# Rescheduling the expert loop and the end-of-round tail of a fused MoE kernel across TensorE, VectorE and ScalarE

A Trainium2 kernel in raw Bass, reviewed for correctness before it was run.

## The reference

~~~python
import math
import jax, jax.numpy as jnp
from jax import lax
import numpy as np
D_MODEL = 1024
BATCH = 1
SEQ = 256
DEPTH = 1
MEM_LEN = 256
POOL_WINDOWS = (2, 4, 8, 16)
N_POOL_GROUPS = 4
D_POOL = D_MODEL
POOL_GROUP = D_POOL // N_POOL_GROUPS
D_LRU = D_MODEL
N_LRU_HEADS = 4
LRU_BLOCK = D_LRU // N_LRU_HEADS
CONV_WIDTH = 4
RG_C = 8.0
N_XATTN_HEADS = 4
XATTN_HEAD_DIM = D_MODEL // N_XATTN_HEADS
N_EXPERTS = 32
TOP_K = 4
D_EXPERT = D_MODEL
SWIGLU_LIMIT = 7.0
SWIGLU_ALPHA = 1.702
EXPERT_BLOCK = 256
RMS_EPS = 1e-6
OFF_POOL = 0
OFF_LRU_X = OFF_POOL + D_POOL
OFF_LRU_Y = OFF_LRU_X + D_LRU
OFF_GATE_A = OFF_LRU_Y + D_LRU
OFF_GATE_B = OFF_GATE_A + D_MODEL
D_IN_TOTAL = OFF_GATE_B + D_MODEL
kernel_name = "hybrid_pool_rglru_xattn_moe"
def rms_norm(x, g):
    xf = x.astype(jnp.float32)
    y = xf * lax.rsqrt(jnp.mean(xf * xf, axis=-1, keepdims=True) + RMS_EPS)
    return (y * g.astype(jnp.float32)).astype(x.dtype)
def pool_mixer(u, w_group, scale):
    B_, S_, _ = u.shape
    uf = u.astype(jnp.float32)
    cs0 = jnp.pad(jnp.cumsum(uf, axis=1), ((0, 0), (1, 0), (0, 0)))
    t = jnp.arange(S_)
    outs = []
    for gi, w in enumerate(POOL_WINDOWS):
        lo, hi = gi * POOL_GROUP, (gi + 1) * POOL_GROUP
        c = cs0[:, :, lo:hi]
        lagged = jnp.pad(c[:, :S_ - w + 1], ((0, 0), (w - 1, 0), (0, 0)))
        cnt = jnp.minimum(t + 1, w).astype(jnp.float32)[None, :, None]
        outs.append((c[:, 1:] - lagged) / cnt - uf[:, :, lo:hi])
    p = jnp.stack(outs, axis=2).astype(u.dtype)
    p = jnp.einsum('bsgi,gij->bsgj', p, w_group).reshape(B_, S_, D_POOL)
    return p * scale
def causal_depthwise_conv(u, conv_w, conv_b):
    C = u.shape[-1]
    out = lax.conv_general_dilated(
        u, conv_w[:, None, :].astype(u.dtype), window_strides=(1,),
        padding=[(CONV_WIDTH - 1, 0)], dimension_numbers=('NWC', 'WIO', 'NWC'),
        feature_group_count=C)
    return out + conv_b
def rg_lru(xr, w_a, b_a, w_x, b_x, lam):
    B_, S_, C = xr.shape
    xh = xr.reshape(B_, S_, N_LRU_HEADS, LRU_BLOCK)
    r = jax.nn.sigmoid(jnp.einsum('bshi,hij->bshj', xh, w_a).reshape(B_, S_, C) + b_a).astype(jnp.float32)
    i = jax.nn.sigmoid(jnp.einsum('bshi,hij->bshj', xh, w_x).reshape(B_, S_, C) + b_x).astype(jnp.float32)
    log_a = RG_C * r * jax.nn.log_sigmoid(lam.astype(jnp.float32))
    a = jnp.exp(log_a)
    mult = jnp.sqrt(jnp.maximum(1.0 - jnp.exp(2.0 * log_a), 0.0))
    mult = jnp.where((jnp.arange(S_) == 0)[None, :, None], 1.0, mult)
    b = mult * i * xr.astype(jnp.float32)
    def combine(left, right):
        a1, b1 = left
        a2, b2 = right
        return a1 * a2, a2 * b1 + b2
    _, hs = lax.associative_scan(combine, (a, b), axis=1)
    return hs.astype(xr.dtype)
def hybrid_mixer(h, w_in, w_pool_group, pool_scale, w_pool_proj, conv_w, conv_b,
                 lru_w_a, lru_b_a, lru_w_x, lru_b_x, lru_lambda, w_lru_proj, w_mix_out):
    z = h @ w_in
    u_pool = z[..., OFF_POOL:OFF_LRU_X]
    u_lru = z[..., OFF_LRU_X:OFF_LRU_Y]
    u_gelu = z[..., OFF_LRU_Y:OFF_GATE_A]
    g_a = z[..., OFF_GATE_A:OFF_GATE_B]
    g_b = z[..., OFF_GATE_B:D_IN_TOTAL]
    y_a = pool_mixer(u_pool, w_pool_group, pool_scale) @ w_pool_proj
    xr = causal_depthwise_conv(u_lru, conv_w, conv_b)
    hr = rg_lru(xr, lru_w_a, lru_b_a, lru_w_x, lru_b_x, lru_lambda)
    y_b = (hr * jax.nn.gelu(u_gelu)) @ w_lru_proj
    m = jax.nn.sigmoid(g_a) * y_a + jax.nn.sigmoid(g_b) * y_b
    return m @ w_mix_out
def cross_attention(hq, memn, w_q, w_kv, w_o):
    B_, S_, _ = hq.shape
    M = memn.shape[1]
    q = (hq @ w_q).reshape(B_, S_, N_XATTN_HEADS, XATTN_HEAD_DIM)
    kv = (memn @ w_kv).reshape(B_, M, 2, N_XATTN_HEADS, XATTN_HEAD_DIM)
    k, v = kv[:, :, 0], kv[:, :, 1]
    s = jnp.einsum('bqhd,bkhd->bhqk', q, k).astype(jnp.float32) * (XATTN_HEAD_DIM ** -0.5)
    p = jax.nn.softmax(s, axis=-1).astype(v.dtype)
    o = jnp.einsum('bhqk,bkhd->bqhd', p, v).reshape(B_, S_, D_MODEL)
    return o @ w_o
def clamped_swiglu(hgu):
    g, u = hgu[..., :D_EXPERT], hgu[..., D_EXPERT:]
    g = jnp.minimum(g, SWIGLU_LIMIT)
    u = jnp.clip(u, -SWIGLU_LIMIT, SWIGLU_LIMIT)
    return (u + 1.0) * (g * jax.nn.sigmoid(SWIGLU_ALPHA * g))
def moe(xn, w_router, b_router, w_gate_up, b_gate_up, w_down, b_down):
    T = xn.shape[0]
    A = T * TOP_K
    logits = (xn @ w_router + b_router).astype(jnp.float32)
    top_val, top_idx = lax.top_k(logits, TOP_K)
    gates = jax.nn.softmax(top_val, axis=-1)
    flat_e = top_idx.reshape(-1).astype(jnp.int32)
    flat_tok = jnp.arange(A, dtype=jnp.int32) // TOP_K
    flat_g = gates.reshape(-1)
    order = jnp.argsort(flat_e)
    s_e, s_tok, s_g = flat_e[order], flat_tok[order], flat_g[order]
    counts = jnp.bincount(flat_e, length=N_EXPERTS).astype(jnp.int32)
    padded = (counts + EXPERT_BLOCK - 1) // EXPERT_BLOCK * EXPERT_BLOCK
    start = jnp.cumsum(counts) - counts
    pend = jnp.cumsum(padded)
    pstart = pend - padded
    dest = pstart[s_e] + (jnp.arange(A, dtype=jnp.int32) - start[s_e])
    n_blocks = -(-(A + N_EXPERTS * (EXPERT_BLOCK - 1)) // EXPERT_BLOCK)
    P = n_blocks * EXPERT_BLOCK
    tok_buf = jnp.zeros((P,), jnp.int32).at[dest].set(s_tok)
    gate_buf = jnp.zeros((P,), xn.dtype).at[dest].set(s_g.astype(xn.dtype))
    block_start = jnp.arange(n_blocks, dtype=jnp.int32) * EXPERT_BLOCK
    block_e = jnp.minimum(jnp.searchsorted(pend, block_start, side='right'), N_EXPERTS - 1)
    def expert_block(args):
        tok, e = args
        xb = xn[tok]
        hact = clamped_swiglu(xb @ w_gate_up[e] + b_gate_up[e])
        return hact @ w_down[e] + b_down[e]
    out = lax.map(expert_block, (tok_buf.reshape(n_blocks, EXPERT_BLOCK), block_e))
    out = out.reshape(P, D_MODEL) * gate_buf[:, None]
    return jnp.zeros_like(xn).at[tok_buf].add(out)
def setup_inputs(seed: int = 0) -> dict:
    key = jax.random.key(seed)
    ks = jax.random.split(key, 32)
    def nrm(k, shape, fan_in):
        return jax.random.normal(k, shape, jnp.float32) * (fan_in ** -0.5)
    def gain(k, shape):
        return 1.0 + 0.05 * jax.random.normal(k, shape, jnp.float32)
    def small(k, shape):
        return 0.01 * jax.random.normal(k, shape, jnp.float32)
    L = DEPTH
    a_init = jax.random.uniform(ks[11], (L, D_LRU), jnp.float32, minval=0.9, maxval=0.999)
    s_init = a_init ** (1.0 / RG_C)
    lru_lambda = jnp.log(s_init) - jnp.log1p(-s_init)
    return {
        "x": jax.random.normal(ks[0], (BATCH, SEQ, D_MODEL), jnp.float32),
        "mem": jax.random.normal(ks[1], (BATCH, MEM_LEN, D_MODEL), jnp.float32),
        "norm_mix": gain(ks[2], (L, D_MODEL)),
        "w_in": nrm(ks[3], (L, D_MODEL, D_IN_TOTAL), D_MODEL),
        "w_pool_group": nrm(ks[4], (L, N_POOL_GROUPS, POOL_GROUP, POOL_GROUP), POOL_GROUP),
        "pool_scale": gain(ks[5], (L, D_POOL)),
        "w_pool_proj": nrm(ks[6], (L, D_POOL, D_MODEL), D_POOL),
        "conv_w": nrm(ks[7], (L, CONV_WIDTH, D_LRU), CONV_WIDTH),
        "conv_b": small(ks[8], (L, D_LRU)),
        "lru_w_a": nrm(ks[9], (L, N_LRU_HEADS, LRU_BLOCK, LRU_BLOCK), LRU_BLOCK),
        "lru_b_a": small(ks[10], (L, D_LRU)),
        "lru_w_x": nrm(ks[12], (L, N_LRU_HEADS, LRU_BLOCK, LRU_BLOCK), LRU_BLOCK),
        "lru_b_x": small(ks[13], (L, D_LRU)),
        "lru_lambda": lru_lambda,
        "w_lru_proj": nrm(ks[14], (L, D_LRU, D_MODEL), D_LRU),
        "w_mix_out": nrm(ks[15], (L, D_MODEL, D_MODEL), D_MODEL),
        "norm_xattn": gain(ks[16], (L, D_MODEL)),
        "norm_mem": gain(ks[17], (L, D_MODEL)),
        "w_q": nrm(ks[18], (L, D_MODEL, D_MODEL), D_MODEL),
        "w_kv": nrm(ks[19], (L, D_MODEL, 2 * D_MODEL), D_MODEL),
        "w_o": nrm(ks[20], (L, D_MODEL, D_MODEL), D_MODEL),
        "norm_moe": gain(ks[21], (L, D_MODEL)),
        "w_router": nrm(ks[22], (L, D_MODEL, N_EXPERTS), D_MODEL),
        "b_router": small(ks[23], (L, N_EXPERTS)),
        "w_gate_up": nrm(ks[24], (L, N_EXPERTS, D_MODEL, 2 * D_EXPERT), D_MODEL),
        "b_gate_up": small(ks[25], (L, N_EXPERTS, 2 * D_EXPERT)),
        "w_down": nrm(ks[26], (L, N_EXPERTS, D_EXPERT, D_MODEL), D_EXPERT),
        "b_down": small(ks[27], (L, N_EXPERTS, D_MODEL)),
        "norm_final": gain(ks[28], (D_MODEL,)),
    }
def reference(x, mem, norm_mix, w_in, w_pool_group, pool_scale, w_pool_proj, conv_w, conv_b,
              lru_w_a, lru_b_a, lru_w_x, lru_b_x, lru_lambda, w_lru_proj, w_mix_out,
              norm_xattn, norm_mem, w_q, w_kv, w_o, norm_moe, w_router, b_router,
              w_gate_up, b_gate_up, w_down, b_down, norm_final):
    B_, S_, D_ = x.shape
    for l in range(DEPTH):
        x = x + hybrid_mixer(rms_norm(x, norm_mix[l]), w_in[l], w_pool_group[l], pool_scale[l],
                             w_pool_proj[l], conv_w[l], conv_b[l], lru_w_a[l], lru_b_a[l],
                             lru_w_x[l], lru_b_x[l], lru_lambda[l], w_lru_proj[l], w_mix_out[l])
        memn = rms_norm(mem, norm_mem[l])
        x = x + cross_attention(rms_norm(x, norm_xattn[l]), memn, w_q[l], w_kv[l], w_o[l])
        xn = rms_norm(x, norm_moe[l]).reshape(B_ * S_, D_)
        x = x + moe(xn, w_router[l], b_router[l], w_gate_up[l], b_gate_up[l],
                    w_down[l], b_down[l]).reshape(B_, S_, D_)
    return rms_norm(x, norm_final)
_drawn_inputs = setup_inputs
def setup_inputs(seed=0):
    import zlib
    import numpy as np
    out = dict(_drawn_inputs(seed))
    spreads = {}
    factors = {'lru_b_a': 27.382, 'lru_b_x': 21.569, 'norm_xattn': 8.0, 'b_gate_up': 8.0, 'b_down': 8.0}
    for name, (base, spread) in spreads.items():
        noise = np.random.default_rng([zlib.crc32(name.encode()), seed]).standard_normal(out[name].shape)
        drawn = base * np.exp(spread * noise) if base else spread * noise
        out[name] = __import__('jax').numpy.asarray(drawn.astype(out[name].dtype))
    for name, factor in factors.items():
        out[name] = (out[name] * factor).astype(out[name].dtype)
    return out
~~~

## The kernel before

This version passed the check below.

Parts that the change does not touch are left out, as marked.

~~~python
from contextlib import ExitStack
import concourse.bass as bass
from concourse import mybir
F32 = mybir.dt.float32
F32R = mybir.dt.float32r
BF16 = mybir.dt.bfloat16
I32 = mybir.dt.int32
U32 = mybir.dt.uint32
ALU = mybir.AluOpType
ACT = mybir.ActivationFunctionType
AX = mybir.AxisListType
P = 128
D = 1024
KT = D // P
T = 256
TT = T // P
HEADS = 4
HD = D // HEADS
WINDOWS = (2, 4, 8, 16)
PAD = max(WINDOWS)
CONV = 4
EPS = 1e-6
EXPERTS = 32
TOPK = 4
LIMIT = 7.0
ALPHA = 1.702
CHUNK = 2048
BANK = 512
SLOTS = 64
ROUNDS = T // SLOTS
GU_CHUNKS = KT
DN_CHUNKS = KT // 2
PER_EXPERT = GU_CHUNKS + DN_CHUNKS
RAW = 6
SPL = 3
BLOCKS = EXPERTS + 1
DVE_COLS = 1280
COLS = ["norm_mix", "norm_mem", "norm_xattn", "norm_moe", "pool_scale", "conv_b", "lru_b_a", "lru_b_x",
        "lru_lambda", "conv_w"]
COL = {name: KT * i for i, name in enumerate(COLS)}
NCOL = KT * (len(COLS) - 1 + CONV)
CONST = {}
# ... lines 43 to 46 left out
NCONST = _at
DENSE = {}
# ... lines 49 to 53 left out
NDENSE = _at
PER_HEAD = ("ra", "rx", "grp")
SPLIT_CHUNKS = [n for n in range(NDENSE) if n not in [DENSE[name] for name in PER_HEAD]]
OPERANDS = ("mem", "h", "pool", "lru", "merged", "xn", "attn")
UNIT, EVAC = {}, []
# ... lines 59 to 65 left out
NUNIT = len(EVAC)
# ... lines 67 to 74 left out
TOKEN_MAJOR = ("v", "mix", "o")
# ... lines 76 to 90 left out
USED = dense_used()
def build(nc, x, mem, cols, consts, dense, bgu, b_router, w_router, norm_final, w_gate_up, w_down, b_down, out):
    ctx = ExitStack()
    sb = lambda name, shape, dt=F32: ctx.enter_context(nc.sbuf_tensor(name, shape, dt))
    sem = lambda name: ctx.enter_context(nc.semaphore(name))
    with ctx:
# ... lines 97 to 112 left out
        ps = ctx.enter_context(nc.psum_tensor("ps", [P, 8, BANK], F32))
# ... lines 114 to 136 left out
        gated = s5[:, 0:2 * D]
        x32, h32 = (s6[:, i * BANK:(i + 1) * BANK].rearrange("p (k c) -> p k c", c=SLOTS) for i in range(2))
        gate, up, sig, lin = (s8[:, BANK * i:BANK * (i + 1)].rearrange("p (k c) -> p k c", c=SLOTS) for i in range(4))
        y_rows = s7[:, 0:D]
        wone = s7[:, D:D + TT * P].rearrange("p (t two c) -> p t two c", t=TT, two=2)
        wturned = s7[:, D + TT * P:D + 2 * TT * P].rearrange("p (t q) -> p t q", t=TT)
        router_w = s9[:, 0:KT * EXPERTS].rearrange("p (k e) -> p k e", e=EXPERTS)
        router_b = s9[:, KT * EXPERTS:(KT + 1) * EXPERTS]
        bdown_sb = s9[0:EXPERTS, BANK:BANK + D]
        fin_g = s0[:, 0:D]
        router = sb("router", [P, 1000])
# ... lines 148 to 163 left out
        nround_i = sb("nround_i", [P, 1], I32)
        gT = sb("gT", [EXPERTS, T])
        loaded = [sem(f"loaded{i}") for i in range(RAW)]
        names = """in_x in_cst in_bgu in_router in_fin
# ... lines 168 to 170 left out
            gelu_arg gelu_sig yb_done m_done lam_done rowmax prob_done part_hi part_rest
            gate_in gate_exp picked gmat_done gT_turned gT_out bd_done bd_added low_cols_ready  route_done grec_done pool_seq
            onehot_ready sel_done x_ready xhi_ready xlo_ready whi_ready wlo_ready gated_out turned
            gate_biased up_biased gate_ready up_ready lin_ready sig_ready h_ready hhi_ready hlo_ready
            y_ready wone_ready wone_turned wturned_ready out_first out_done added fin_sq fin_root fin_rec result written""".split()
        S = {n: sem(n) for n in names}
        in_mem = [sem(f"in_mem{t}") for t in range(TT)]
        freed = {"dve": S["freed_dve"], "act": S["freed_act"], "lo": S["lo_done"]}
        block = ctx.enter_context(nc.Block())
        PER_ROUND = PER_EXPERT * EXPERTS
# ... lines 181 to 239 left out
        def _(pool):
# ... lines 241 to 248 left out
            pool.dma_start(router_b, b_router).then_inc(S["in_router"], 16)
            pool.dma_start(bdown_sb, b_down).then_inc(S["in_router"], 16)
            pool.wait_ge(S["part_hi"], 2)
            nc.gpsimd.tensor_tensor(rest_rows, rest_rows, xpart[1], ALU.subtract).then_inc(S["part_rest"], 1)
# ... lines 253 to 285 left out
        def _(act):
# ... lines 287 to 297 left out
            def units(name, n, fn):
                for j in range(n):
                    u = UNIT[name] + j
                    act.wait_ge(S["unit_done"], u + 1)
                    fn(j, ps[:, u % 8, :])
            two = lambda b: b.rearrange("p (k t) -> p k t", t=T)
            next_split = [0]
# ... lines 305 to 328 left out
            def evacuate(name, j, fn):
                u = UNIT[name] + j
                act.wait_ge(S["unit_done"], u + 1)
                fn(j, ps[:, u % 8, :])
            squares(0, mem_rows, rows(s9), lambda t: (in_mem[t], 16))
            weights_after("k", -3)
# ... lines 335 to 342 left out
            units("v", 4, lambda j, b: nc.scalar.activation(
                v_rows[:, j // 2, (j % 2) * BANK:(j % 2 + 1) * BANK], b, ACT.Copy).then_inc(S["freed_act"], 1))
            high_from_psum("xT", "norm_mix")
            weights_after("v", 3)
# ... lines 347 to 439 left out
                nc.scalar.activation(whi[:, place(i) % SPL, :], raw[:, place(i) % RAW, :], ACT.Copy)\
                    .then_inc(S["whi_ready"], 1)
            def x_high(r, e):
                act.wait_ge(S["x_ready"], r * BLOCKS + e + 1)
                nc.scalar.activation(xpair[:, :, 0:SLOTS], x32, ACT.Copy).then_inc(S["xhi_ready"], 1)
            def rows_out(r, e, i):
                act.wait_ge(S["chunk_used"], number(r, e, i))
                for b in range(4):
                    nc.scalar.activation(gated[:, b * BANK:(b + 1) * BANK], ps[:, b, :], ACT.Copy)\
                        .then_inc(S["gated_out"], 1)
            def rows_copied(r, e, chunks=PER_EXPERT):
                act.wait_ge(S["chunk_used"], number(r, e - 1, chunks))
                act.wait_ge(S["out_done"], r * BLOCKS + e)
                nc.scalar.activation(y_rows, ps[:, 4:6, :].rearrange("p b n -> p (b n)"), ACT.Copy)\
                    .then_inc(S["y_ready"], 1)
            def gate_sigmoid(count):
                act.wait_ge(S["gate_ready"], count)
                nc.scalar.activation(sig, gate, ACT.Sigmoid, scale=ALPHA).then_inc(S["sig_ready"], 1)
            def h_high(count):
                act.wait_ge(S["h_ready"], count)
                nc.scalar.activation(hpair[:, :, 0:SLOTS], h32, ACT.Copy).then_inc(S["hhi_ready"], 1)
            act.sem_inc(S["gated_out"], 4)
            n = needed_rounds(act)
            with act.Fori(0, n) as r:
                for i in range(DN_CHUNKS, PER_EXPERT):
                    if i == DN_CHUNKS + 2:
                        x_high(r, 0)
                    split(r, 0, i)
                rows_out(r, 0, PER_EXPERT)
                x_high(r, 1)
                with act.Fori(1, EXPERTS) as e:
                    done = r * EXPERTS + e
                    for i in range(PER_EXPERT):
                        if i == 2:
                            rows_copied(r, e)
                        if i == 5:
                            gate_sigmoid(done)
                        if i == 6:
                            h_high(done)
                        if i == 10:
                            rows_out(r, e, GU_CHUNKS)
                        if i == 11:
                            x_high(r, e + 1)
                        split(r, e, i)
                rows_copied(r, EXPERTS)
                for i in range(DN_CHUNKS):
                    split(r, EXPERTS, i)
                    if i == 1:
                        gate_sigmoid((r + 1) * EXPERTS)
                        h_high((r + 1) * EXPERTS)
                rows_copied(r, EXPERTS + 1, DN_CHUNKS)
            act.preload_act_table(ACT.Sqrt)
            for t in range(TT):
                act.wait_ge(S["added"], n * (2 * BLOCKS) + (1 + 2 + t - TT))
                nc.scalar.activation(rest_rows[:, t, :], res[:, t, :], ACT.Square,
                                     accum_out=ssum[:, 8 + t:9 + t]).then_inc(S["fin_sq"], 1)
                act.wait_ge(S["fin_sq"], t + 1)
                nc.scalar.activation(root[:, 8 + t:9 + t], ssum[:, 8 + t:9 + t], ACT.Sqrt, scale=1.0 / D,
                                     bias=EPS).then_inc(S["fin_root"], 1)
        @block.vector
        def _(dve):
            V = nc.vector
            seq = [0]
            def link(ins):
                seq[0] += 1
                ins.then_inc(S["dve_seq"], 1)
                dve.wait_ge(S["dve_seq"], seq[0])
            def units(name, n, fn):
                for j in range(n):
                    u = UNIT[name] + j
                    dve.wait_ge(S["unit_done"], u + 1)
                    fn(j, ps[:, u % 8, :])
            two = lambda b: b.rearrange("p (k t) -> p k t", t=T)
            def normalise(n, src, dst):
                dve.wait_ge(S["rooted"], n + 1)
                link(V.reciprocal(rstd[:, 2 * n:2 * n + 2], root[:, 2 * n:2 * n + 2]))
                for t in range(TT):
                    V.tensor_scalar(dst[:, t, :], src[:, t, :], rstd[:, 2 * n + t:2 * n + t + 1], None, ALU.mult)\
                        .then_inc(S["normed"], 1)
            def gained(dst, gain):
                def fn(j, b):
                    V.tensor_scalar(dst[:, 2 * j, :], b[:, 0:T], p_(gain, 2 * j), None, ALU.mult)\
                        .then_inc(S["dve_seq"], 1)
                    seq[0] += 1
                    V.tensor_scalar(dst[:, 2 * j + 1, :], b[:, T:2 * T], p_(gain, 2 * j + 1), None, ALU.mult)\
                        .then_inc(S["freed_dve"], 1)
                return fn
            def copied(dst):
                return lambda j, b: V.tensor_copy(dst[:, 2 * j:2 * j + 2, :], two(b)).then_inc(S["freed_dve"], 1)
            def low_from_psum(name, operand, gain):
                def fn(j, b):
                    dve.wait_ge(S["hi_done"], split_tiles(operand, 2 * j + 1))
                    for k in (2 * j, 2 * j + 1):
                        V.scalar_tensor_tensor(act_lo[:, k, :], b[:, (k % 2) * T:(k % 2 + 1) * T],
                                               p_(gain, k) if gain else 1.0, act_hi[:, k, :].bitcast(F32), ALU.mult,
# ... lines 535 to 644 left out
            def onto_residual(j, b):
                part = res[:, j // 2, (j % 2) * BANK:(j % 2 + 1) * BANK]
                V.tensor_tensor(part, part, b, ALU.add).then_inc(S["freed_dve"], 1)
            units("mix", 4, onto_residual)
# ... lines 649 to 672 left out
            bias = router_b.unsqueeze(1).broadcast_to([P, TT, EXPERTS])
            V.tensor_tensor(logit, ps[:, u % 8, 0:TT * EXPERTS].rearrange("p (t e) -> p t e", e=EXPERTS), bias, ALU.add)\
                .then_inc(S["freed_dve"], 1)
            dve.wait_ge(S["freed_dve"], evacuated(u)[1])
# ... lines 677 to 694 left out
            dve.wait_ge(S["unit_done"], u + 1)
            got = ps[:, u % 8, 0:3 * EXPERTS].rearrange("p (t e) -> p t e", e=EXPERTS)
            link(V.tensor_copy(rankp, got[:, 0:TT, :]))
            V.tensor_reduce(cntmax, got[:, TT, :], AX.X, ALU.max).then_inc(S["freed_dve"], 1)
# ... lines 699 to 717 left out
            def x_whole(r, e):
                dve.wait_ge(S["sel_done"], r * BLOCKS + e + 1)
                V.tensor_tensor(x32, ps[:, 6, :].rearrange("p (k c) -> p k c", c=SLOTS), gain,
                                ALU.mult).then_inc(S["x_ready"], 1)
            def x_low(r, e):
                dve.wait_ge(S["xhi_ready"], r * BLOCKS + e + 1)
                V.tensor_tensor(xpair[:, :, SLOTS:], x32, xpair[:, :, 0:SLOTS].bitcast(F32),
                                ALU.subtract).then_inc(S["xlo_ready"], 1)
            dve.wait_ge(S["in_bgu"], 16)
            def add_bias(r, e, count):
                dve.wait_ge(S["turned"], count)
                for n, (dst, name) in enumerate(((gate, "gate_biased"), (up, "up_biased"))):
                    b = bgu_sb[:, bass.ds(e, 1), KT * n:KT * (n + 1)].rearrange("p o k -> p (o k)").unsqueeze(2)
                    V.tensor_tensor(dst, ps[:, 6 + n, :].rearrange("p (k c) -> p k c", c=SLOTS),
                                    b.broadcast_to([P, KT, SLOTS]), ALU.add).then_inc(S[name], 1)
                dve.wait_ge(S["gate_biased"], count)
                V.tensor_scalar(gate, gate, LIMIT, None, ALU.min).then_inc(S["gate_ready"], 1)
            def swiglu(count):
                dve.wait_ge(S["up_biased"], count)
                V.tensor_scalar(up, up, LIMIT, -LIMIT, ALU.min, ALU.max).then_inc(S["up_ready"], 1)
# ... lines 738 to 743 left out
            def h_low(count):
                dve.wait_ge(S["hhi_ready"], count)
                V.tensor_tensor(hpair[:, :, SLOTS:], h32, hpair[:, :, 0:SLOTS].bitcast(F32),
                                ALU.subtract).then_inc(S["hlo_ready"], 1)
            def weighted_onehot(r, e):
                dve.wait_ge(S["gmat_done"], TT)
                dve.wait_ge(S["wone_turned"], r * BLOCKS + e)
                for t in range(TT):
                    V.tensor_scalar(wone[:, t, :, :],
                                    iota[:, bass.ds(r * SLOTS, SLOTS)].unsqueeze(1).broadcast_to([P, 2, SLOTS]),
                                    rank_or_no[:, t, bass.ds(e - 1, 1)], gmat[:, t, bass.ds(e - 1, 1)], ALU.is_equal,
                                    ALU.mult).then_inc(S["wone_ready"], 1)
            def onehot_turned(r, e, bank=4):
                dve.wait_ge(S["wone_turned"], r * BLOCKS + e + 1)
                dve.wait_ge(S["out_done"], r * BLOCKS + e)
                V.tensor_copy(wturned, ps[:, bank, 0:TT * P].rearrange("p (t q) -> p t q", t=TT))\
                    .then_inc(S["wturned_ready"], 1)
            def add_rows(r, e, t, bank=4):
                dve.wait_ge(S["out_done"] if t else S["out_first"], r * BLOCKS + e + t)
                dve.wait_ge(S["added"], 2 * (r * BLOCKS + e) + t)
                V.tensor_tensor(res[:, t, :], res[:, t, :],
                                ps[:, bank + 2 * t:bank + 2 + 2 * t, :].rearrange("p b n -> p (b n)"), ALU.add)\
                    .then_inc(S["added"], 1)
            dve.sem_inc(S["wone_turned"], 1)
            dve.sem_inc(S["out_done"], 1)
            dve.sem_inc(S["added"], 2)
            n = needed_rounds(dve)
            with dve.Fori(0, n) as r:
                select(r, 0)
                for i in range(DN_CHUNKS, PER_EXPERT):
                    if i == DN_CHUNKS + 2:
                        x_whole(r, 0)
                        x_low(r, 0)
                        dve.wait_ge(S["sel_done"], r * BLOCKS + 1)
                        select(r, 1)
                    split(r, 0, i)
                dve.wait_ge(S["chunk_used"], number(r, 0, PER_EXPERT))
                x_whole(r, 1)
                x_low(r, 1)
                with dve.Fori(1, EXPERTS) as e:
                    done = r * EXPERTS + e
                    for i in range(PER_EXPERT):
                        if i == 1:
                            weighted_onehot(r, e)
                        if i == 3:
                            add_bias(r, e - 1, done)
                        if i == 4:
                            onehot_turned(r, e)
                        if i == 5:
                            swiglu(done)
                        if i == 6:
                            h_low(done)
                        if i == 7:
                            add_rows(r, e, 0)
                            dve.wait_ge(S["sel_done"], r * BLOCKS + e + 1)
                            select(r, e + 1)
                        if i == 9:
                            add_rows(r, e, 1)
                        if i == 11:
                            dve.wait_ge(S["chunk_used"], number(r, e, GU_CHUNKS))
                            x_whole(r, e + 1)
                        split(r, e, i)
                    x_low(r, e + 1)
                weighted_onehot(r, EXPERTS)
                split(r, EXPERTS, 0)
                add_bias(r, EXPERTS - 1, (r + 1) * EXPERTS)
                onehot_turned(r, EXPERTS, 2)
                swiglu((r + 1) * EXPERTS)
                h_low((r + 1) * EXPERTS)
                split(r, EXPERTS, 1)
                split(r, EXPERTS, 2)
                with dve.If(r < 1):
                    dve.wait_ge(S["gT_turned"], 1)
                    V.tensor_copy(gT[:], ps[0:EXPERTS, 7, 0:T]).then_inc(S["gT_out"], 1)
                weighted_onehot(r, EXPERTS + 1)
                for t in range(TT):
                    add_rows(r, EXPERTS, t, 0)
                split(r, EXPERTS, 3)
                onehot_turned(r, EXPERTS + 1, 0)
                with dve.If(r < 1):
                    for t, bank in enumerate((6, 2)):
                        dve.wait_ge(S["bd_done"], t + 1)
                        dve.wait_ge(S["added"], 2 * EXPERTS + 2)
                        V.tensor_tensor(res[:, t, :], res[:, t, :],
                                        ps[:, bank:bank + 2, :].rearrange("p b n -> p (b n)"), ALU.add)\
                            .then_inc(S["bd_added"], 1)
                dve.wait_ge(S["bd_added"], TT)
                for t in range(TT):
                    add_rows(r, EXPERTS + 1, t)
                dve.wait_ge(S["added"], 2 * (r + 1) * BLOCKS + 2)
            dve.wait_ge(S["in_fin"], 16)
            for t in range(TT):
                dve.wait_ge(S["fin_root"], t + 1)
                link(V.reciprocal(rstd[:, 8 + t:9 + t], root[:, 8 + t:9 + t]))
                V.scalar_tensor_tensor(res[:, t, :], res[:, t, :], rstd[:, 8 + t:9 + t], fin_g, ALU.mult, ALU.mult)\
                    .then_inc(S["result"], 1)
        @block.tensor
        def _(pe):
            def begin(u):
                if u >= 8:
                    eng, count = evacuated(u - 8)
                    pe.wait_ge(freed[eng], count)
                return ps[:, u % 8, :]
            def chunk(name, j):
                n = DENSE[name] + j
                pe.wait_ge(loaded[n % RAW], 16 * (n // RAW + 1))
                return raw[:, n % RAW, :]
            def transposed(name, src):
                for j in range(KT // 2):
                    b = begin(UNIT[name] + j)
                    for k in (2 * j, 2 * j + 1):
                        for t in range(TT):
                            at = (k % 2) * T + t * P
                            last = nc.tensor.transpose(b[:, at:at + P], src[:, t, k * P:(k + 1) * P], ident)
                    last.then_inc(S["unit_done"], 1)
            def parts(name, j):
                m = SPLIT_CHUNKS.index(DENSE[name] + j)
                pe.wait_ge(S["dense_hi_ready"], m + 1)
                pe.wait_ge(S["dense_lo_ready"], m + 1)
                return whi[:, m % SPL, :], wlo[:, m % SPL, :]
            def tiles_ready(operand, k):
                pe.wait_ge(S["hi_done"], split_tiles(operand, k))
                pe.wait_ge(S["lo_done"], split_tiles(operand, k))
            def feature_major(name, operand):
                for j in range(KT // 2):
                    w_hi, w_lo = (w.rearrange("p (k n) -> p k n", n=2 * P) for w in parts(name, j))
                    b = begin(UNIT[name] + j)
                    for n in range(2):
                        cut = slice(n * P, (n + 1) * P)
                        for k in range(KT):
                            if j == 0 and n == 0:
                                tiles_ready(operand, k)
                            o = b[:, n * T:(n + 1) * T]
                            nc.tensor.matmul(o, w_hi[:, k, cut], act_hi[:, k, :], start=k == 0, stop=False)
                            nc.tensor.matmul(o, w_hi[:, k, cut], act_lo[:, k, :], start=False, stop=False)
                            last = nc.tensor.matmul(o, w_lo[:, k, cut], act_hi[:, k, :], start=False,
                                                    stop=k == KT - 1)
                    last.then_inc(S["unit_done"], 1)
            def token_major(name, operand):
                banks = [begin(UNIT[name] + i) for i in range(4)]
                for j in range(KT // 2):
                    w_hi, w_lo = (w.rearrange("p (k n) -> p k n", n=D) for w in parts(name, j))
                    for kk in range(2):
                        k = 2 * j + kk
                        tiles_ready(operand, k)
                        for t in range(TT):
                            mine = slice(t * P, (t + 1) * P)
                            for h in range(2):
                                b, cut = banks[2 * t + h], slice(h * BANK, (h + 1) * BANK)
                                nc.tensor.matmul(b, act_hi[:, k, mine], w_hi[:, kk, cut], start=k == 0, stop=False)
                                nc.tensor.matmul(b, act_hi[:, k, mine], w_lo[:, kk, cut], start=False, stop=False)
                                last = nc.tensor.matmul(b, act_lo[:, k, mine], w_hi[:, kk, cut], start=False,
                                                        stop=k == KT - 1)
                                if k == KT - 1:
# ... lines 898 to 900 left out
            def per_head(name, act_f):
                w = chunk(name, 0).rearrange("p (h k n) -> p h k n", h=HEADS, k=2)
                for h in range(HEADS):
                    b = begin(UNIT[name] + h)
                    for n in range(2):
                        for k in range(2):
                            last = nc.tensor.matmul(b[:, n * T:(n + 1) * T], w[:, h, k, n * P:(n + 1) * P],
                                                    act_f[:, 2 * h + k, :], start=k == 0, stop=k == 1)
                    last.then_inc(S["unit_done"], 1)
# ... lines 910 to 932 left out
            for h in range(HEADS):
                b = begin(UNIT["score"] + h)
                for q in range(TT):
                    for k in range(2):
                        last = nc.tensor.matmul(b[:, q * T:(q + 1) * T], q_f[:, 2 * h + k, q * P:(q + 1) * P],
                                                k_f[:, 2 * h + k, :], start=k == 0, stop=k == 1)
                last.then_inc(S["unit_done"], 1)
            for h in range(HEADS):
                pe.wait_ge(S["prob_done"], TT * (h + 1))
                b = begin(UNIT["pT"] + h)
                for m in range(TT):
                    for q in range(TT):
                        at = m * T + q * P
                        last = nc.tensor.transpose(b[:, at:at + P], prob[:, h, q, m * P:(m + 1) * P], ident)
                last.then_inc(S["unit_done"], 1)
            for h in range(HEADS):
                pe.wait_ge(S["freed_act"], evacuated(UNIT["pT"] + h)[1])
                b = begin(UNIT["oT"] + h)
                for n in range(2):
                    for m in range(TT):
                        at = h * HD + n * P
                        last = nc.tensor.matmul(b[:, n * T:(n + 1) * T], v_rows[:, m, at:at + P], probT[:, h, m, :],
                                                start=m == 0, stop=m == TT - 1)
                last.then_inc(S["unit_done"], 1)
# ... lines 957 to 962 left out
            for t in range(TT):
                for k in range(KT):
                    last = nc.tensor.matmul(b[:, t * EXPERTS:(t + 1) * EXPERTS], xn_f[:, k, t * P:(t + 1) * P],
                                            router_w[:, k, :], start=k == 0, stop=k == KT - 1)
            last.then_inc(S["unit_done"], 1)
# ... lines 968 to 970 left out
            for n, terms in enumerate((((lower, 0),), ((whole, 0), (lower, 1)), ((whole, 0), (whole, 1)))):
                for i, (m, t) in enumerate(terms):
                    last = nc.tensor.matmul(b[:, n * EXPERTS:(n + 1) * EXPERTS], m, pick16[:, t, :], start=i == 0,
                                            stop=i == len(terms) - 1)
            last.then_inc(S["unit_done"], 1)
            def chunk_products(r, e, i, pair, tiles, bank, opens, closes):
                n = number(r, e, i) - CHUNKS_0
                pe.wait_ge(S["whi_ready"], n + 1)
                pe.wait_ge(S["wlo_ready"], n + 1)
                pe.wait_ge(S["low_cols_ready"], n + 1)
                for b in range(4):
                    start, stop = b < opens, b >= 4 - closes
                    w = slice(b * BANK, (b + 1) * BANK)
                    nc.tensor.matmul(ps[:, bank(b), :], pair[:, tiles[b], :], whi[:, place(i) % SPL, w], start=start,
                                     stop=False)
                    ins = nc.tensor.matmul(ps[:, bank(b), :], pair[:, tiles[b], :], wlo[:, place(i) % SPL, w],
                                           start=False, stop=stop)
                ins.then_inc(S["chunk_used"], 1)
            def gate_up(r, e, i, k):
                chunk_products(r, e, i, xpair, [k] * 4, lambda b: b, 4 * (k == 0), 4 * (k == KT - 1))
            def down(r, e, i, j):
                chunk_products(r, e, i, hpair, [2 * j, 2 * j, 2 * j + 1, 2 * j + 1], lambda b: 4 + b % 2,
                               2 * (j == 0), 2 * (j == DN_CHUNKS - 1))
            def select(r, e):
                pe.wait_ge(S["onehot_ready"], (r * BLOCKS + e + 1) * TT)
                pe.wait_ge(S["added"], 2 * (r * BLOCKS + (1 if isinstance(e, int) else e)))
                for k in range(KT):
                    for n in range(3):
                        for t in range(TT):
                            last = nc.tensor.matmul(ps[:, 6, k * SLOTS:(k + 1) * SLOTS],
                                                    xpart[n][:, t, k * P:(k + 1) * P], onehot[:, t, :],
                                                    start=n == 0 and t == 0, stop=n == 2 and t == TT - 1)
                last.then_inc(S["sel_done"], 1)
            def input_ready(r, e):
                pe.wait_ge(S["x_ready"], r * BLOCKS + e + 1)
                pe.wait_ge(S["xhi_ready"], r * BLOCKS + e + 1)
                pe.wait_ge(S["xlo_ready"], r * BLOCKS + e + 1)
                pe.wait_ge(S["gated_out"], (r * EXPERTS + e) * 4 + 4)
            def turn_weights(r, e, bank=4):
                pe.wait_ge(S["wone_ready"], TT * (r * BLOCKS + e))
                for t in range(TT):
                    last = nc.tensor.transpose(ps[:, bank, t * P:(t + 1) * P],
                                               wone[:, t, :, :].rearrange("p two c -> p (two c)"), ident)
                last.then_inc(S["wone_turned"], 1)
            def output(r, e, t, bank=4):
                if t == 0:
                    pe.wait_ge(S["wturned_ready"], r * BLOCKS + e)
                for h in range(2):
                    last = nc.tensor.matmul(ps[:, bank + 2 * t + h, :], wturned[:, t, :],
                                            y_rows[:, h * BANK:(h + 1) * BANK], start=True, stop=True)
                last.then_inc(S["out_done"] if t else S["out_first"], 1)
            def hidden_ready(r, e, count):
                pe.wait_ge(S["h_ready"], count)
                pe.wait_ge(S["hhi_ready"], count)
                pe.wait_ge(S["hlo_ready"], count)
                if not isinstance(e, int):
                    pe.wait_ge(S["added"], 2 * (r * BLOCKS + e) + 1)
            def turn(r, e):
                pe.wait_ge(S["gated_out"], (r * EXPERTS + e) * 4 + 8)
                pe.wait_ge(S["x_ready"], r * BLOCKS + e + 2)
                for j in range(2 * KT):
                    last = nc.tensor.matmul(ps[:, 6 + j // KT, (j % KT) * SLOTS:(j % KT + 1) * SLOTS],
                                            gated[:, j * P:(j + 1) * P], fold, start=True, stop=True)
                last.then_inc(S["turned"], 1)
            pe.wait_ge(S["freed_dve"], evacuated(NUNIT - 1)[1])
            pe.wait_ge(S["part_hi"], 3)
            n = needed_rounds(pe)
            with pe.Fori(0, n) as r:
                select(r, 0)
                input_ready(r, 0)
                for k in range(GU_CHUNKS):
                    gate_up(r, 0, DN_CHUNKS + k, k)
                select(r, 1)
                turn(r, 0)
                with pe.Fori(1, EXPERTS) as e:
                    done = r * EXPERTS + e
                    input_ready(r, e)
                    for k in range(GU_CHUNKS):
                        if k == 2:
                            pe.wait_ge(S["y_ready"], r * BLOCKS + e)
                            turn_weights(r, e)
                        if k == 4:
                            output(r, e, 0)
                        if k == 6:
                            pe.wait_ge(S["up_biased"], done)
                            output(r, e, 1)
                        gate_up(r, e, k, k)
                    select(r, e + 1)
                    hidden_ready(r, e, done)
                    for j in range(DN_CHUNKS):
                        down(r, e, GU_CHUNKS + j, j)
                    turn(r, e)
                turn_weights(r, EXPERTS, 2)
                pe.wait_ge(S["y_ready"], r * BLOCKS + EXPERTS)
                for t in range(TT):
                    output(r, EXPERTS, t, 0)
                pe.wait_ge(S["up_biased"], (r + 1) * EXPERTS)
                with pe.If(r < 1):
                    pe.wait_ge(S["gmat_done"], TT)
                    pe.wait_ge(S["in_router"], 48)
                    for t in range(TT):
                        last = nc.tensor.transpose(ps[0:EXPERTS, 7, t * P:(t + 1) * P], gmat[:, t, 1:EXPERTS + 1],
                                                   ident)
                    last.then_inc(S["gT_turned"], 1)
                hidden_ready(r, EXPERTS, (r + 1) * EXPERTS)
                def weighted_biases(t, bank):
                    for h in range(2):
                        last = nc.tensor.matmul(ps[:, bank + h, :], gT[:, t * P:(t + 1) * P],
                                                bdown_sb[:, h * BANK:(h + 1) * BANK], start=True, stop=True)
                    last.then_inc(S["bd_done"], 1)
                down(r, EXPERTS, 0, 0)
                down(r, EXPERTS, 1, 1)
                with pe.If(r < 1):
                    pe.wait_ge(S["gT_out"], 1)
                    weighted_biases(0, 6)
                down(r, EXPERTS, 2, 2)
                pe.wait_ge(S["added"], 2 * (r * BLOCKS + EXPERTS) + 2)
                with pe.If(r < 1):
                    weighted_biases(1, 2)
                turn_weights(r, EXPERTS + 1, 0)
                down(r, EXPERTS, 3, 3)
                pe.wait_ge(S["y_ready"], r * BLOCKS + EXPERTS + 1)
                pe.wait_ge(S["wturned_ready"], r * BLOCKS + EXPERTS + 1)
                pe.wait_ge(S["bd_added"], 1)
                for t in range(TT):
                    output(r, EXPERTS + 1, t)
INPUTS = ("x", "mem", "cols", "consts", "dense", "bgu", "b_router", "w_router", "norm_final", "w_gate_up", "w_down",
          "b_down")
def kernel(x, mem, norm_mix, w_in, w_pool_group, pool_scale, w_pool_proj, conv_w, conv_b, lru_w_a, lru_b_a, lru_w_x,
           lru_b_x, lru_lambda, w_lru_proj, w_mix_out, norm_xattn, norm_mem, w_q, w_kv, w_o, norm_moe, w_router,
           b_router, w_gate_up, b_gate_up, w_down, b_down, norm_final):
    import numpy as np
    import concourse.bacc as bacc
    from concourse.bass_utils import run_bass_kernel_spmd
    a = {k: np.asarray(v) for k, v in locals().items() if k not in ("np", "bacc", "run_bass_kernel_spmd")}
    one = lambda name: a[name][0]
    tiles = lambda v: v.reshape(-1, P).T
    cols = np.concatenate([tiles(one(n)) for n in COLS[:-1]] + [tiles(one("conv_w").reshape(-1))], 1)
    consts = np.zeros((P, NCONST), np.float32)
    part = lambda name: consts[:, CONST[name][0]:CONST[name][1]]
    part("ident")[:] = np.eye(P)
    part("fold")[:] = np.concatenate([np.eye(SLOTS)] * 2)
    part("before")[:] = np.triu(np.ones((P, P)), 1)
    part("ones")[:] = 1
    part("iota")[:] = np.arange(T)
    part("inv")[:] = np.concatenate([w / np.minimum(np.arange(PAD) + 1, w) for w in WINDOWS])
    def by_columns(w):
        return w.reshape(KT, P, -1, 2 * P).transpose(2, 1, 0, 3).reshape(-1, P, CHUNK)
    def by_rows(w):
        return w.reshape(KT // 2, 2, P, D).transpose(0, 2, 1, 3).reshape(-1, P, CHUNK)
    def by_heads(w):
        return w.reshape(HEADS, 2, P, HD).transpose(2, 0, 1, 3).reshape(1, P, CHUNK)
    w_in_ = one("w_in")
    kv = one("w_kv")
    section = lambda i: by_columns(w_in_[:, i * D:(i + 1) * D])
    stages = {"k": by_columns(kv[:, :D]), "v": by_rows(kv[:, D:]), "lrux": section(1), "pool": section(0),
              "ra": by_heads(one("lru_w_a")), "rx": by_heads(one("lru_w_x")), "grp": by_heads(one("w_pool_group")),
              "gelu": section(2), "ga": section(3), "gb": section(4), "pp": by_columns(one("w_pool_proj")),
              "lp": by_columns(one("w_lru_proj")), "mix": by_rows(one("w_mix_out")), "q": by_columns(one("w_q")),
              "o": by_rows(one("w_o"))}
    dense = np.concatenate([stages[n] for n in DENSE], 0)
    arrays = {"x": a["x"][0], "mem": a["mem"][0], "cols": cols, "consts": consts, "dense": dense,
              "bgu": one("b_gate_up").reshape(EXPERTS, 2 * KT, P).transpose(2, 0, 1),
              "b_router": np.broadcast_to(one("b_router"), (P, EXPERTS)), "w_router": one("w_router"),
              "norm_final": np.broadcast_to(a["norm_final"], (P, D)),
# ... lines 1136 to 1139 left out
    args = {k: nc.dram_tensor(f"in_{k}", v.shape, mybir.dt.from_np(v.dtype), kind="ExternalInput").ap()
            for k, v in arrays.items()}
    args["out"] = nc.dram_tensor("out", (T, D), F32, kind="ExternalOutput").ap()
# ... lines 1143 to 1146 left out
~~~

## The change

The change overlaps more work in the expert loop and in the tail of each round. The fold-transpose `turn(r, e)` moves between the second and third down-projection chunks, so after the loop's last trip the next SwiGLU can start while the remaining down chunks still run. In the tail, bias, sigmoid and SwiGLU of the last expert move ahead of the weight splits. The outputs, the gate transpose and the down-bias products are interleaved with the last four down chunks so that TensorE waits less.

~~~diff
--- before.py
+++ after.py
@@ -480,14 +480,14 @@
                             rows_out(r, e, GU_CHUNKS)
                         if i == 11:
                             x_high(r, e + 1)
                         split(r, e, i)
-                rows_copied(r, EXPERTS)
+                gate_sigmoid((r + 1) * EXPERTS)
                 for i in range(DN_CHUNKS):
                     split(r, EXPERTS, i)
-                    if i == 1:
-                        gate_sigmoid((r + 1) * EXPERTS)
+                    if i == 0:
                         h_high((r + 1) * EXPERTS)
+                        rows_copied(r, EXPERTS)
                 rows_copied(r, EXPERTS + 1, DN_CHUNKS)
             act.preload_act_table(ACT.Sqrt)
             for t in range(TT):
                 act.wait_ge(S["added"], n * (2 * BLOCKS) + (1 + 2 + t - TT))
@@ -798,27 +798,27 @@
                             dve.wait_ge(S["sel_done"], r * BLOCKS + e + 1)
                             select(r, e + 1)
                         if i == 9:
                             add_rows(r, e, 1)
-                        if i == 11:
+                        if i == 10:
                             dve.wait_ge(S["chunk_used"], number(r, e, GU_CHUNKS))
                             x_whole(r, e + 1)
                         split(r, e, i)
                     x_low(r, e + 1)
                 weighted_onehot(r, EXPERTS)
+                add_bias(r, EXPERTS - 1, (r + 1) * EXPERTS)
+                swiglu((r + 1) * EXPERTS)
                 split(r, EXPERTS, 0)
-                add_bias(r, EXPERTS - 1, (r + 1) * EXPERTS)
-                onehot_turned(r, EXPERTS, 2)
-                swiglu((r + 1) * EXPERTS)
                 h_low((r + 1) * EXPERTS)
                 split(r, EXPERTS, 1)
+                onehot_turned(r, EXPERTS, 2)
                 split(r, EXPERTS, 2)
+                weighted_onehot(r, EXPERTS + 1)
+                for t in range(TT):
+                    add_rows(r, EXPERTS, t, 0)
                 with dve.If(r < 1):
                     dve.wait_ge(S["gT_turned"], 1)
                     V.tensor_copy(gT[:], ps[0:EXPERTS, 7, 0:T]).then_inc(S["gT_out"], 1)
-                weighted_onehot(r, EXPERTS + 1)
-                for t in range(TT):
-                    add_rows(r, EXPERTS, t, 0)
                 split(r, EXPERTS, 3)
                 onehot_turned(r, EXPERTS + 1, 0)
                 with dve.If(r < 1):
                     for t, bank in enumerate((6, 2)):
@@ -1057,39 +1057,40 @@
                         gate_up(r, e, k, k)
                     select(r, e + 1)
                     hidden_ready(r, e, done)
                     for j in range(DN_CHUNKS):
+                        if j == 2:
+                            turn(r, e)
                         down(r, e, GU_CHUNKS + j, j)
-                    turn(r, e)
                 turn_weights(r, EXPERTS, 2)
+                def weighted_biases(t, bank):
+                    for h in range(2):
+                        last = nc.tensor.matmul(ps[:, bank + h, :], gT[:, t * P:(t + 1) * P],
+                                                bdown_sb[:, h * BANK:(h + 1) * BANK], start=True, stop=True)
+                    last.then_inc(S["bd_done"], 1)
                 pe.wait_ge(S["y_ready"], r * BLOCKS + EXPERTS)
+                hidden_ready(r, EXPERTS, (r + 1) * EXPERTS)
+                down(r, EXPERTS, 0, 0)
                 for t in range(TT):
                     output(r, EXPERTS, t, 0)
+                down(r, EXPERTS, 1, 1)
                 pe.wait_ge(S["up_biased"], (r + 1) * EXPERTS)
                 with pe.If(r < 1):
                     pe.wait_ge(S["gmat_done"], TT)
                     pe.wait_ge(S["in_router"], 48)
                     for t in range(TT):
                         last = nc.tensor.transpose(ps[0:EXPERTS, 7, t * P:(t + 1) * P], gmat[:, t, 1:EXPERTS + 1],
                                                    ident)
                     last.then_inc(S["gT_turned"], 1)
-                hidden_ready(r, EXPERTS, (r + 1) * EXPERTS)
-                def weighted_biases(t, bank):
-                    for h in range(2):
-                        last = nc.tensor.matmul(ps[:, bank + h, :], gT[:, t * P:(t + 1) * P],
-                                                bdown_sb[:, h * BANK:(h + 1) * BANK], start=True, stop=True)
-                    last.then_inc(S["bd_done"], 1)
-                down(r, EXPERTS, 0, 0)
-                down(r, EXPERTS, 1, 1)
+                down(r, EXPERTS, 2, 2)
+                pe.wait_ge(S["added"], 2 * (r * BLOCKS + EXPERTS) + 2)
+                turn_weights(r, EXPERTS + 1, 0)
                 with pe.If(r < 1):
                     pe.wait_ge(S["gT_out"], 1)
                     weighted_biases(0, 6)
-                down(r, EXPERTS, 2, 2)
-                pe.wait_ge(S["added"], 2 * (r * BLOCKS + EXPERTS) + 2)
+                down(r, EXPERTS, 3, 3)
                 with pe.If(r < 1):
                     weighted_biases(1, 2)
-                turn_weights(r, EXPERTS + 1, 0)
-                down(r, EXPERTS, 3, 3)
                 pe.wait_ge(S["y_ready"], r * BLOCKS + EXPERTS + 1)
                 pe.wait_ge(S["wturned_ready"], r * BLOCKS + EXPERTS + 1)
                 pe.wait_ge(S["bd_added"], 1)
                 for t in range(TT):
~~~

## The check

The check is the build for the chip, then a run in the instruction-level simulator with its race detector on. The run must end, and the outputs must be finite and agree with the reference within bounds. The ways it can end:

A. it passes
B. a data race: two accesses to the same memory (SBUF, PSUM or DRAM) that nothing orders, a PSUM bank conflict among them
C. a semaphore race: a wait that different increments can meet, or an increment or clear that is not ordered with a wait and can change what the wait sees
D. deadlock or hang: instructions wait on each other for ever, whether the build finds the cycle, the simulator stops, or the run times out
E. NaN or inf turns up in an output or on the way
F. wrong values: finite, but they differ from the reference by more than the check allows
G. a read of memory that was never written or still holds another tile's data, or an access out of bounds
H. the build refuses the kernel: no space, an operand or instruction that the hardware rules do not allow, or a check of the builder such as low-precision accumulation
I. the chip stops the program with an error

## The review, before the run

Chunk numbering: `number(r, e, i)` counts twelve chunks per expert. Call N = `number(r, 32, 0)` = `number(r, 31, 12)`. The down chunks of iteration 31 are then N-4 to N-1.

**hpair in the tail (least trust).** `h_high` on ScalarE writes `hpair[:, :, 0:SLOTS]` and `h_low` on VectorE writes the other half. `down` on TensorE reads tiles `2*j` and `2*j+1`. The last expert's write must follow all four `down(r, 31, ...)`.

- Before the change, ScalarE ran `rows_copied(r, EXPERTS)` first. Its `act.wait_ge(S["chunk_used"], number(r, e - 1, chunks))` demands N, and that protected hpair as well as banks 4 and 5.
- Now the order is `gate_sigmoid`, `split(r, EXPERTS, 0)`, `h_high`, and only then `rows_copied`.
- `h_high` waits for `h_ready`. That follows `swiglu` and `add_bias`, which wait for `turned` >= (r+1)*32, that is `turn(r, 31)`.
- The same change puts `turn` under `if j == 2`, so `turned` now proves only chunks N-4 and N-3 finished.
- `split(r, 32, 0)` reuses a whi slot of depth `SPL = 3`. Its body is mostly left out, but the slot needs only chunk N-3 used, a count of N-2.
- `x_high`, `x_low` and `weighted_onehot(r, 32)` bring no later TensorE progress: their evidence is `chunk_used` at chunk 8, `x_ready` or `xhi_ready`, and `wone_turned` of iteration 31.

So down chunks N-2 and N-1, which read hpair tiles 4 to 7, have no ordering against `h_high`, nor against `h_low`, which waits only on `hhi_ready`. In practice TensorE probably finishes first, because VectorE still has two splits, the bias and SwiGLU to do. Values would then be right, but no semaphore enforces it. Round 0 always reaches this tail. Inside the loop the same write is safe: `rows_copied` at i == 2 precedes `h_high` at i == 6.

**Banks 6 and 7 in the loop.** `select(r, e+1)` waits for `added` >= 2*(33r+e+1), which covers `add_rows(r, e, 1)`. `turn` waits for `x_ready` of e+1, so bank 6 has been read. Safe.

**gated and banks 0-3.** `turn` waits for `gated_out` = 4*(32r+e)+8; with the initial 4 that is exactly `rows_out(r, e)`. The next write of `gated` waits for later gate-up chunks. Safe.

**x32.** `x_whole` moved to i == 10. The previous `x_low` waited for `xhi_ready`, and the gate-up chunks whose `chunk_used` VectorE waits for ahead of `x_whole` come after TensorE's wait for `xlo_ready`, so both readers are past. Safe.

**Deadlock, loop.** ScalarE runs `rows_out` before split 10, and VectorE runs `x_whole` before split 10. Neither needs down j >= 2, so `turn` at j == 2 can proceed.

**Deadlock, tail.** `down(32, 0)` needs `y_ready` and `hlo_ready`, both reachable from N chunks. `output(r, 32, 0)` needs `wturned`, after VectorE split 1, whose ScalarE part needs N-1. Chunks 2 and 3 need N and N+1. The `added` wait of 66r+66 is met by `add_rows(r, 32, 1)` before the gT copy. No cycle.

**Tail banks.** Bank 2 holds the turned weights until `wturned_ready`. Bank 0 is reused after the `added` wait. Bank 7 for gT is freed by `up_biased` and then `gT_out`. `weighted_biases(1, 2)` follows the `added` wait. `output(r, 33, 1)` waits for `bd_added` >= 1. Safe. Down's open groups sit in banks 4 and 5, while the interleaved matmuls use other banks, so the zero regions in the Trainium skill's "PSUM — Partial Sum Buffer" do not interfere.

**Counts.** `y_ready` and `wone_turned` rise 33 per round and `added` 66, unchanged. gate, up, sig, lin and h32 keep their handshakes. Shapes, dtypes and arithmetic are untouched.

Chances: A 14%, B 77%, C 1%, D 3%, E 0.5%, F 2.5%, G 0.5%, H 1%, I 0.5%.

Forecast: B.

## The result

The version failed with a data race.

~~~text
RaceCondition: Single-core race (core 0)
WRITE(act_lo) without proper synchronization with prior op READ(act_lo) which is PE instruction #7507, but this WRITE is only synchronized with PE instructions through #7503.
Prior Instruction I-5165 :  PE Matmult out=[dt.float32@ps_set+2560:[[4096, 128], [1, 512]]] in=[dt.float32r@wlo_set+512:[[6144, 128], [1, 512]], dt.float32r@act_lo_set+1536:[[2048, 128], [1, 128]]] start_tensor_calc=False stop_tensor_calc=False tile_size=(128, 128) tile_position=(0, 0) 
Current Instruction I-1208 : ACT Activation wait:S[h_ready]>=R[Activation_tmp_1194] out=[dt.float32r@act_lo_set+1024:[[2048, 128], [128, 8], [1, 64]]] in=[dt.float32@s6_set+512:[[2176, 128], [1, 512]], 0, 1, 0] func=ActivationFunctionType.Copy  update:S[hhi_ready]++1
Prior Instruction Traceback:
  File
~~~

## The repair

A later version passed the same check. Against the failing version:

~~~diff
--- before.py
+++ after.py
@@ -479,18 +479,19 @@
                         if i == 10:
                             rows_out(r, e, GU_CHUNKS)
                         if i == 11:
                             x_high(r, e + 1)
                         split(r, e, i)
                 gate_sigmoid((r + 1) * EXPERTS)
                 for i in range(DN_CHUNKS):
                     split(r, EXPERTS, i)
                     if i == 0:
+                        act.wait_ge(S["chunk_used"], number(r, EXPERTS, 0))
                         h_high((r + 1) * EXPERTS)
                         rows_copied(r, EXPERTS)
                 rows_copied(r, EXPERTS + 1, DN_CHUNKS)
             act.preload_act_table(ACT.Sqrt)
             for t in range(TT):
                 act.wait_ge(S["added"], n * (2 * BLOCKS) + (1 + 2 + t - TT))
                 nc.scalar.activation(rest_rows[:, t, :], res[:, t, :], ACT.Square,
                                      accum_out=ssum[:, 8 + t:9 + t]).then_inc(S["fin_sq"], 1)
                 act.wait_ge(S["fin_sq"], t + 1)
~~~

## Why

**The two instructions.** The message names a ScalarE Copy that waits for `h_ready`, raises `hhi_ready` and reads `s6` from element 512, which is `h32`. That is `h_high`. It writes `act_lo` from element 1024 as 8 tiles of step 128, the first 64 columns of each, so `hpair` is evidently a view of `act_lo` there (the line that makes it is left out).

The earlier reader takes 128 columns at element 1536. (1536 - 1024) / 128 = 4, so it reads tile 4. In `down`, tiles are `[2 * j, 2 * j, 2 * j + 1, 2 * j + 1]`, so j = 2. The output at element 2560 is bank 5 and the `wlo` offset is 512, so b = 1. This is the `wlo` product of b = 1 in the third down chunk.

**Why nothing orders them.** Three moves combine: VectorE now runs `swiglu((r + 1) * EXPERTS)` before `onehot_turned(r, EXPERTS, 2)`, whose wait for `wone_turned` had covered all four down chunks of trip 31, and the two below.

- TensorE now runs `turn(r, e)` under `if j == 2:`, ahead of `down` 2 and 3. The count of `turned` used to follow all four down chunks. Now it proves only the first two.
- ScalarE now runs `h_high((r + 1) * EXPERTS)` before `rows_copied(r, EXPERTS)`. The latter's `act.wait_ge(S["chunk_used"], number(r, e - 1, chunks))` had covered all four chunks of trip 31.

In the tail, `h_high` waits for `h_ready`. That follows `swiglu` and `add_bias`, which waits for `turned` of trip 31. Nothing visible before it on ScalarE proves more: `split(r, EXPERTS, 0)` reuses a slot of three, so it should need no chunk later than the second down chunk (its wait is left out).

The tool's numbers fit. If matmuls are numbered consecutively and #7503 is the last of `turn`, then #7504 to #7507 are the hi and lo products of b = 0 and b = 1 of `down` 2. #7507 is then exactly the reader named, and also the last reader of tile 4. That the numbering counts only these is an inference.

**Which call.** The message does not say which of the two `h_high` calls it means. Inside the loop, `rows_copied(r, e)` at `i == 2` precedes `h_high(done)` at `i == 6`, so that call is ordered. The repair touches only the tail call, and the repaired version passes. The reader therefore belongs to trip e = 31; the tail's own `down(r, EXPERTS, 2, 2)` comes after `hidden_ready`, hence after this write.

**The repair.** The one added line is `act.wait_ge(S["chunk_used"], number(r, EXPERTS, 0))`. All chunks numbered below that have then finished: each round has 8 + 31 * 12 + 4 = 384 chunks, equal to `PER_EXPERT * EXPERTS`, so the numbering runs on without a gap and this is the count after trip 31.

It cures the race, because the wait is a real order between the last down matmuls and the write. It covers `h_low` as well, which waits for `hhi_ready`. It makes no cycle: chunks 2 and 3 of trip 31 need nothing that ScalarE issues after the wait. Every other reordering stayed and passed.

By reading, either putting `turn` back after the four chunks or putting `rows_copied` back first would also restore the order (not run).

**Not settled.** The message does not give the round. Nor does it show whether any value came out wrong, or whether `h_low` would have been reported next.

## On a chip

Yes, it could do harm: the Trainium skill's "Trainium Architecture — The Big Picture" says engines run in parallel and are ordered only by semaphores, and the code has none here. If ScalarE got ahead, the last down chunks of trip 31 would multiply the next expert's hidden values and give finite wrong sums with no error. Whether the timing on a chip ever allows that is not shown.

## The review in hindsight

The review was right in cause and letter. The deciding step was "The same change puts `turn` under `if j == 2`, so `turned` now proves only chunks N-4 and N-3 finished", joined with the observation that `rows_copied` now follows `h_high`. It named the buffer, the writer and the readers, "hpair tiles 4 to 7". The tool reported tile 4.

It also separated the safe in-loop write from the tail write by the place of `rows_copied` at `i == 2`, which the repair bears out.

One small slip lies in the deadlock paragraph: "whose ScalarE part needs N-1". On ScalarE, `rows_copied(r, EXPERTS)` stands between split 0 and split 1, so split 1 in effect needs a count of N. The conclusion of no cycle stands, since N does not depend on the tail.

## What to carry to other kernels

When an instruction that raises a semaphore moves earlier in its engine's stream, list everything that its count used to prove, and check each buffer that relied on the part now missing. A wait inside a helper may also protect a buffer that the helper never touches, as `rows_copied` did for `hpair`, so moving the helper moves that protection. Check a peeled tail separately from the loop body: here the same write was ordered in the loop and unordered in the tail.
